# A change to a kernel

A Trainium2 kernel in raw Bass. Each change is traced through the code before it is run; then its result is given, and at the end why.

## The inputs

From the reference program:

~~~python
D_MODEL = 1024
BATCH = 1
SEQ = 256
DEPTH = 2
EPS = 1e-6
HEAD_DIM = 64
Q_BLOCK = 128
LRU_WIDTH = 512
LRU_BLOCKS = 8
LRU_BLOCK = LRU_WIDTH // LRU_BLOCKS
CONV_WIDTH = 4
LRU_C = 8.0
NSA_HEADS = 8
NSA_KV_GROUPS = 2
NSA_HPG = NSA_HEADS // NSA_KV_GROUPS
CMP_LEN = 32
CMP_STRIDE = 16
CMP_HIDDEN = 128
SLC_LEN = 64
SLC_TOPN = 8
WIN = 512
FORCE_SCORE = 1e4
DSA_HEADS = 16
DSA_KV_HEADS = 2
DSA_HPG = DSA_HEADS // DSA_KV_HEADS
IDX_HEADS = 8
IDX_DIM = 64
IDX_TOPK_MAX = 256
D_FF = -(-8 * D_MODEL // (3 * 256)) * 256
NSA_Q = NSA_HEADS * HEAD_DIM
NSA_KV = NSA_KV_GROUPS * HEAD_DIM
IN0_SIZES = (LRU_WIDTH, LRU_WIDTH, NSA_Q, NSA_KV, NSA_KV, NSA_KV, NSA_KV, NSA_KV, NSA_KV, NSA_HEADS * 3)
IN0 = sum(IN0_SIZES)
MIX0 = LRU_WIDTH + NSA_Q
IN1_SIZES = (DSA_HEADS * HEAD_DIM, DSA_KV_HEADS * HEAD_DIM, DSA_KV_HEADS * HEAD_DIM, IDX_HEADS * IDX_DIM, IDX_DIM, IDX_HEADS)
IN1 = sum(IN1_SIZES)
MIX1 = DSA_HEADS * HEAD_DIM
CTX_LEN = 256
GRID_W = 64
SGU_HEADS = 4
def setup_inputs(seed=0):
    out = dict(first_inputs(seed))
    for name, value in second_inputs(seed + 1).items():
        if name != "x":
            out[name + "_2"] = value
    return out
def setup_inputs(seed=0):
    import zlib
    import numpy as np
    out = dict(_drawn_inputs(seed))
    spreads = {}
    factors = {'l0_norm_mix': 3.662,
     'l0_norm_ffn': 3.116,
     'l0_mod_b': 3.351,
     'l0_conv_b': 5.316,
     'l0_lru_ba': 8.0,
     'l0_lru_bx': 8.0,
     'l0_cmp_pe_k': 6.521,
     'l0_cmp_w1_k': 2.673,
     'l1_norm_mix': 3.104,
     'l1_norm_ffn': 3.239,
     'l1_mod_b': 3.961,
     'ctx_2': 3.563,
     'b_ada_2': 4.067,
     'sgu_norm_2': 8.0,
     'b_sgu_2': 8.0,
     'q_lora_norm_2': 8.0,
     'kv_lora_norm_2': 8.0,
     'q_norm_2': 8.0,
     'k_norm_2': 8.0}
    for name, (base, spread) in spreads.items():
        noise = np.random.default_rng([zlib.crc32(name.encode()), seed]).standard_normal(out[name].shape)
        drawn = base * np.exp(spread * noise) if base else spread * noise
        out[name] = __import__('jax').numpy.asarray(drawn.astype(out[name].dtype))
    for name, factor in factors.items():
        out[name] = (out[name] * factor).astype(out[name].dtype)
    return out
~~~

## The kernel

This version passes the check below. Parts that the changes do not touch are left out, as marked.

~~~python
from collections import namedtuple
from contextlib import ExitStack
import numpy as np
import concourse.bass as bass
from concourse import mybir
F32 = mybir.dt.float32
ACT = mybir.ActivationFunctionType
ALU = mybir.AluOpType
X = mybir.AxisListType.X
P = 128
D = 1024
DC = D // P
# ... lines 13 to 54 left out
def ffn_pieces(layer):
    return [(kind, layer, s) for s in range(-(-F // 512)) for kind in ("wg", "wu", "wd")]
# ... lines 57 to 88 left out
def weight_pieces():
# ... lines 90 to 96 left out
    for layer in range(2):
# ... lines 98 to 103 left out
        for g in range(NG):
            out += [("moe", layer, kind, g, s) for kind in range(3) for s in range(4)]
    return out
def program(nc, A):
    ctx = ExitStack()
    with ctx:
# ... lines 110 to 127 left out
        scr = sb("scr", SCR)
# ... lines 129 to 166 left out
        slot_of, before, landed, count = [], [], [], [0] * max(MOE_SLOTS)
# ... lines 168 to 190 left out
        pe_to_dve, dve_read = sem("pe_to_dve"), sem("dve_read")
        pe_to_act, act_read = sem("pe_to_act"), sem("act_read")
        pe_phase, act_phase, dve_phase = sem("pe_phase"), sem("act_phase"), sem("dve_phase")
        dve_chain, act_chain = sem("dve_chain"), sem("act_chain")
# ... lines 195 to 348 left out
        def source(key):
            kind = key[0]
            def cols(w, o, n):
                return [((0, P), (0, DC * n), w[:, o:o + n].rearrange("(c p) n -> p c n", p=P))]
            if kind == "ada":
# ... lines 354 to 356 left out
            if kind == "in0":
                return cols(A["l0_w_in"], *in0_cols[key[1]])
            if kind == "in1":
                return cols(A["l1_w_in"], *in1_cols[key[1]])
            if kind == "in2":
                return cols(A["w_in_2"][key[1]], *in2_cols[key[2]])
            if kind == "lru":
# ... lines 364 to 369 left out
            if kind == "cmp":
                return [((0, P), (i * 2048, 2048), A[n].rearrange("(c p) n -> p c n", p=P))
                        for i, n in enumerate(("l0_cmp_w1_k", "l0_cmp_w1_v"))]
            if kind == "out":
# ... lines 374 to 383 left out
            if kind == "wg" or kind == "wu":
                n = min(512, F - key[2] * 512)
                return cols(A[f"l{key[1]}_ffn_{kind}"], key[2] * 512, n)
            if kind == "wd":
# ... lines 388 to 390 left out
            if kind == "mla":
# ... lines 392 to 396 left out
            if kind == "tab":
                return [((0, P), (0, C_CAUSAL), A["shape_tables"][:, 0:C_CAUSAL])]
            if kind == "moe":
                return [((0, P), (0, SLOT), moe_source(*key[1:]))]
            if kind == "out2":
# ... lines 402 to 404 left out
        def moe_source(layer, kind, group, s):
            w = A[("w_gate_2", "w_up_2", "w_down_2")[kind]][layer]
            if kind < 2:
# ... lines 408 to 514 left out
        def _(pe):
            n = {"dve": 0, "act": 0, "columns_read": 0, "jobs_read": 0, "piece": 0, "phase": 0, "ln": 0, "unit": 0, "ada": 0, "gu": 0,
                 "squares": 0, "x": 0, "h": 0, "fresh": False, "turned": 0, "from_act": 0, "from_dve": 0, "moe_bank": 0, "xs": 0,
                 "weights": 0, "spread": 0}
# ... lines 519 to 534 left out
            def barrier():
                n["phase"] += 1
                pe.drain().then_inc(pe_phase, 1)
# ... lines 538 to 568 left out
            def settle():
                while owed:
                    owed.pop(0)
                    pe.drain().then_inc(slots_released, 1)
# ... lines 573 to 1138 left out
                wr = v3(wrt, layer * P, DC, NE)
                b = bank_for_dve()
                for t in range(NT):
                    to_tok(b[:, t * NE:(t + 1) * NE], wr, 0, NE, t, h=mhT, signal=pe_to_dve if t else None)
                def turn_tokens(t):
                    for half in range(2):
                        b = bank_for_act()
                        for c in range(4):
                            turn(b[:, c * P:(c + 1) * P], mhT[:, half * 4 + c, t * P:(t + 1) * P],
                                 pe_to_act if c == 3 else None)
                turn_tokens(0)
                from_dve()
                b = bank_for_dve()
                for t in range(NT):
                    turn(b[0:NE, t * P:(t + 1) * P], aff[stream][:, t, :], pe_to_dve if t else None)
                turn_tokens(1)
                from_dve()
                b = bank_for_dve()
                for t in range(NT):
                    turn(b[:, t * NE:(t + 1) * NE], exs[2][:, t * P:(t + 1) * P],
                         pe_to_dve if t else None)
                n["from_dve"] += 1
                n["from_act"] += 1
            def experts(layer, streams):
                m = moe_buffers[layer]
                hidT, pgw, pgT, pm, xtok, xs, ys = m.hidT, m.pgw, m.pgT, m.pm, m.xtok, m.xs, m.ys
                ns = len(streams)
                groups = NG * layer
                halves_ = 2 * NG * layer
                bank_free = {b: None for b in range(4, 8)}
                def next_bank(consumed, value):
                    b = 4 + n["moe_bank"] % 4
                    n["moe_bank"] += 1
                    if bank_free[b] is not None:
                        pe.wait_ge(*bank_free[b])
                    bank_free[b] = (consumed, value)
                    return banks[b]
                def gather(g):
                    for s in streams:
                        for half in range(2):
                            n["xs"] += 1
                            b = next_bank(xs_ready, n["xs"])
                            for c in range(4):
                                cols = slice(256 * (2 * half + c // 2) + c % 2, 256 * (2 * half + c // 2 + 1), 2)
                                for t in range(NT):
                                    mm(b[:, c * P:(c + 1) * P], xtok[s][:, t, cols],
                                       pm[s][:, t, g * P:(g + 1) * P], start=(t == 0), stop=(t == 1),
                                       signal=gathered if t and c == 3 else None)
                def turn_weights(g):
                    for i, s in enumerate(streams):
                        n["xs"] += 1
                        b = next_bank(xs_ready, n["xs"])
                        pe.wait_ge(weights_ready, halves_ + g * ns + i + 1)
                        for t in range(NT):
                            turn(b[:, t * P:(t + 1) * P], pgw[s][:, t, :], weights_turned if t else None)
                    n["weights"] = n["xs"]
                def spread(g):
                    pe.wait_ge(y_read, groups + g + 1)
                    pe.wait_ge(xs_ready, n["weights"])
                    for s in streams:
                        for j in range(4):
                            n["spread"] += 1
                            b = next_bank(spread_added, n["spread"])
                            for i in range(2):
                                c = 2 * j + i
                                mm(b[:, i * T:(i + 1) * T], ys[s][:, c * P:(c + 1) * P], pgT[s],
                                   signal=spread_done if i else None)
                pe.wait_ge(dve_made_for_pe, n["from_dve"])
                pe.wait_ge(act_made_for_pe, n["from_act"])
                gather(0)
                for g in range(NG):
                    pe.wait_ge(xs_ready, n["xs"])
                    for kind in range(2):
                        for s4 in range(4):
                            w = use(("moe", layer, kind, g, s4)).rearrange("p (e s n) -> p e s n", e=GE, s=2)
                            for c2 in range(2):
                                c = 2 * s4 + c2
                                for i, s in enumerate(streams):
                                    for j in range(GE):
                                        last = c2 == 1 and i == ns - 1 and j == GE - 1
# ... lines 1219 to 1230 stand in the diff
                            turn(banks[2 * s][:, f * P:(f + 1) * P], hid[s][:, f * P:(f + 1) * P],
                                 hid_turned if f == 3 else None)
                    for b in range(4, 8):
                        if bank_free[b] is not None:
                            pe.wait_ge(*bank_free[b])
                        bank_free[b] = (y_read, groups + g + 1)
                    for f in range(4):
                        w = use(("moe", layer, 2, g, f)).rearrange("p (e n) -> p e n", e=GE)
                        for i, s in enumerate(streams):
                            if f == 0:
                                pe.wait_ge(hid_copied, halves_ + g * ns + i + 1)
                            for half in range(2):
                                for j in range(GE):
                                    last = half == 1 and i == ns - 1 and j == GE - 1
                                    mm(banks[4 + 2 * s + half][32 * j:32 * j + 32, :],
                                       hidT[s][:, f, 32 * j:32 * j + 32],
                                       w[:, j, half * 512:(half + 1) * 512], start=(f == 0), stop=(f == 3),
                                       signal=slots_released if last else None)
                    pe.drain().then_inc(y_ready, 1)
                spread(NG - 1)
            for layer in range(LAYERS):
                mixers(layer, 0)
                mixers(layer, 1)
                for s in ((0, 1) if layer == 0 else (1,)):
                    route(layer, s)
                experts(layer, (0, 1) if layer == 0 else (1,))
            for c in range(DC):
                b = banks[c // 2]
                pe.wait_ge(spread_added, n["spread"] - 3 + c // 2)
                for t in range(NT):
                    turn(b[:, (c % 2) * T + t * P:(c % 2) * T + (t + 1) * P],
                         xT[:, c, t * P:(t + 1) * P], pe_to_dve if c % 2 and t else None)
        @block.scalar
        def _(act):
            n = {"act": 0, "phase": 0, "ln": 0, "chain": 0, "gu": 0, "unit": 0, "from_dve": 0,
                 "x": 0, "xn": 0, "ada": 0, "from_pe": 0, "moe_bank": 0, "gathered": 0, "weights": 0}
            def barrier():
                n["phase"] += 1
                act.drain().then_inc(act_phase, 1)
                act.wait_ge(pe_phase, n["phase"])
                act.wait_ge(dve_phase, n["phase"])
            def link(ins):
                n["chain"] += 1
                ins.then_inc(act_chain, 1)
                act.wait_ge(act_chain, n["chain"])
            def job():
                k = n["act"]
                n["act"] += 1
                act.wait_ge(pe_to_act, k + 1)
                return banks[2 + k % 2]
            def from_dve():
                n["from_dve"] += 1
                act.wait_ge(dve_made_for_act, n["from_dve"])
            def preload(function):
                nc.scalar.activation(small[:, 118:119], ones[:, 0:1], function)
            def norm_sums(src, std_, sq, chunks=True):
                preload(ACT.Sqrt)
                for c in CHUNKS:
                    if chunks:
                        n["x"] += 1
                        act.wait_ge(x_ready, n["x"])
                    nc.scalar.activation(sq[:, c, :], src[:, c, :], ACT.Square).then_inc(squares_ready, 1)
                b = job()
                nc.scalar.activation(std_, b[:, 0:T], ACT.Sqrt, bias=eps, scale=1.0 / D).then_inc(act_read, 1)
                std_written.append(n["act"])
            def norm_shift(dst, xn_, B, scale=None):
                for c in range(DC):
                    n["xn"] += 1
                    act.wait_ge(xn_ready, n["xn"])
                    nc.scalar.activation(dst[:, c, :], xn_[:, c, :], ACT.Identity, bias=B(c),
                                         scale=scale(c) if scale else 1.0).then_inc(h_ready, 1)
            def norm(src, dst, xn_, B, std_, sq, chunks=True, scale=None):
                norm_sums(src, std_, sq, chunks)
                if B:
                    norm_shift(dst, xn_, B, scale)
            def ada_pieces(count):
                for _ in range(count):
                    k = n["ada"]
                    n["ada"] += 1
                    act.wait_ge(ada_rows, k + 1)
# ... lines 1311 to 1408 left out
            act.drain().then_inc(act_made_for_pe, 1)
# ... lines 1410 to 1428 left out
            for m in range(8):
                for k in (2 * m, 2 * m + 1) if m < 4 else ():
# ... lines 1431 to 1435 left out
                    act.drain().then_inc(act_made_for_dve, 1)
# ... lines 1437 to 1450 left out
            def mixers(layer, stream):
# ... lines 1452 to 1464 left out
                act.drain().then_inc(act_made_for_pe, 1)
# ... lines 1466 to 1468 left out
                if full_:
# ... lines 1470 to 1474 left out
                                         ACT.Gelu_apprx_tanh).then_inc(act_read, 1)
                    act.wait_ge(act_read, n["act"])
                    for t in range(NT):
                        nc.scalar.activation(qsq[:, 0, t, :], vg[:, t, :], ACT.Square,
                                             accum_out=ms[:, t:t + 1])
                    act.drain().then_inc(act_made_for_dve, 1)
                from_pe()
                for g in range(2):
                    b = banks[6 + g][:, :].rearrange("p (c t) -> p c t", c=2)
                    nc.scalar.activation(ksq[:, g], b, ACT.Square)
                    nc.scalar.activation(kTn[:, g::2, T * stream:T * stream + T], b, ACT.Identity,
                                         scale=vec("k_nope", layer))
                act.drain().then_inc(act_made_for_pe, 1)
                for t in range(NT):
                    b = job()
                    nc.scalar.copy(vv[:, 2 * stream + t, :], b[:, :]).then_inc(act_read, 1)
                if full_:
                    from_pe()
                    for g in range(2):
                        b = banks[4 + g][:, :].rearrange("p (c t) -> p c t", c=2)
                        nc.scalar.activation(qsq[:, g], b, ACT.Square)
                        nc.scalar.activation(qTn[:, g::2, :], b, ACT.Identity, scale=vec("q_nope", layer))
                    b = job()
                    b = b[:, :].rearrange("p (c t) -> p c t", c=2)
                    nc.scalar.activation(qrsq, b, ACT.Square)
                    nc.scalar.activation(qraw if stream else qTr, b, ACT.Identity,
                                         scale=vec("q_rope", layer)).then_inc(act_read, 1)
                    act.drain().then_inc(act_made_for_pe, 1)
                from_dve()
                if full_:
                    nc.scalar.activation(ms, ms, ACT.Sqrt)
                nc.scalar.activation(rk, rk, ACT.Sqrt)
                act.drain().then_inc(act_made_for_dve, 1)
                if full_:
                    from_dve()
                    nc.scalar.activation(rqs, rqs, ACT.Sqrt).then_inc(act_made_for_dve, 1)
                    units2 = mla_units()
                    nk = 2 * T if stream else T
                    def V2(i, b):
                        qt, c = units2[i]
                        return nc.scalar.copy(yT[:, 4 + 2 * c:6 + 2 * c, qt * P:(qt + 1) * P],
                                              b[:, 0:2 * P].rearrange("p (g t) -> p g t", g=2))
                    attention(len(units2), 1, pr2, pt2, lambda i: nk // P, V2)
                    n["x"] += DC
            def route(layer, stream):
                src = xT if stream else cT
                cond = 0 if stream else 1
                mxn, mhT, mstd, xtok = (moe_buffers[layer].mxn, moe_buffers[layer].mhT, moe_buffers[layer].mstd,
                                        moe_buffers[layer].xtok)
                from_dve()
                norm(src, mhT, mxn, lambda c: mod(2 + layer, 3, c, 1, cond), mstd, mhT, False)
                from_dve()
                scores = small[:, 128:160] if stream == 0 else small[:, 200:232]
                nc.scalar.activation(scores, scores, ACT.Exp).then_inc(act_made_for_dve, 1)
                for t in range(NT):
                    for half in range(2):
                        b = job()
                        nc.scalar.copy(xtok[stream][:, t, half * 512:(half + 1) * 512], b[:, :]).then_inc(act_read, 1)
                act.drain().then_inc(act_made_for_pe, 1)
            def experts(layer, streams):
                hidT, pgT, xs = moe_buffers[layer].hidT, moe_buffers[layer].pgT, moe_buffers[layer].xs
                ns = len(streams)
                groups = NG * layer
                halves_ = 2 * NG * layer
                def next_bank():
                    b = 4 + n["moe_bank"] % 4
                    n["moe_bank"] += 1
                    return banks[b]
                def take_gathered():
                    for s in streams:
                        for half in range(2):
                            n["gathered"] += 1
                            act.wait_ge(gathered, n["gathered"])
                            nc.scalar.copy(xs[s][:, 4 * half:4 * half + 4, :],
                                           next_bank()[:, :].rearrange("p (c t) -> p c t", c=4)).then_inc(xs_ready, 1)
                def take_weights():
                    for s in streams:
                        n["weights"] += 1
                        act.wait_ge(weights_turned, n["weights"])
                        nc.scalar.copy(pgT[s], next_bank()[:, 0:T]).then_inc(xs_ready, 1)
# ... lines 1555 to 1568 stand in the diff
                            .then_inc(hid_copied, 1)
                n["moe_bank"] += 4 * ns
            for layer in range(LAYERS):
                mixers(layer, 0)
                mixers(layer, 1)
                for s in ((0, 1) if layer == 0 else (1,)):
                    route(layer, s)
                experts(layer, (0, 1) if layer == 0 else (1,))
        @block.gpsimd
        def _(pool):
            n = {"unit": 0}
            def attention(N, segs, pr_, nb_of):
                for i in range(N):
                    u = n["unit"] + i
                    nk = nb_of(i) * P // segs
                    for g in range(2):
                        pool.wait_ge(inverse_ready, 2 * u + g + 1)
                        for s in range(segs):
                            p_ = pr_[:, u % 2, g, s * nk:(s + 1) * nk]
                            ins = nc.gpsimd.tensor_scalar(p_, p_, inverses[:, u % 2, g, s:s + 1], None, ALU.mult)
                        ins.then_inc(probs_ready, 1)
                n["unit"] += N
            units, units1, units2 = nsa_units(), dsa_units(), mla_units()
            attention(len(units), 2, pr, lambda i: 2 * (units[i][0] + 1))
            attention(len(units1), 2, pr1, lambda i: 2 * (units1[i][0] + 1))
            for keys_ in (T, 2 * T, 2 * T):
                attention(len(units2), 1, pr2, lambda i: keys_ // P)
        @block.vector
        def _(dve):
            n = {"dve": 0, "phase": 0, "ln": 0, "chain": 0, "gu": 0, "unit": 0, "from_act": 0, "acc": 0,
                 "ada": 0, "ada_first": 0, "groups": 0, "products": 0, "index": 0, "from_pe": 0, "moe_bank": 0,
                 "spread": 0}
            def barrier():
                n["phase"] += 1
                dve.drain().then_inc(dve_phase, 1)
                dve.wait_ge(pe_phase, n["phase"])
                dve.wait_ge(act_phase, n["phase"])
            def link(ins):
                n["chain"] += 1
                ins.then_inc(dve_chain, 1)
                dve.wait_ge(dve_chain, n["chain"])
            def job():
                k = n["dve"]
                n["dve"] += 1
                dve.wait_ge(pe_to_dve, k + 1)
                return banks[k % 2]
            def from_act():
                n["from_act"] += 1
                dve.wait_ge(act_made_for_dve, n["from_act"])
            tt, ts_, stt = nc.vector.tensor_tensor, nc.vector.tensor_scalar, nc.vector.scalar_tensor_tensor
            def bc(ap, axis, shape):
                return ap.unsqueeze(axis).to_broadcast(shape)
            def norm_root(std_):
                dve.wait_ge(act_read, std_written[n["ln"]])
                n["ln"] += 1
                link(nc.vector.reciprocal(std_, std_))
            def norm_scale(src, dst, xn_, std_, A_):
                for c in range(DC):
                    if A_ is None:
                        ins = tt(xn_[:, c, :], src[:, c, :], std_, ALU.mult)
                    else:
                        ins = stt(xn_[:, c, :], src[:, c, :], A_(c), std_, ALU.mult, ALU.mult)
                    if dst is not None:
                        ins.then_inc(xn_ready, 1)
            def norm(src, dst, xn_, std_, A_=None):
                norm_root(std_)
                norm_scale(src, dst, xn_, std_, A_)
            def residual(dst, gate):
                for c in CHUNKS:
                    n["acc"] += 1
                    dve.wait_ge(acc_ready, n["acc"])
                    ins = stt(dst[:, c, :], banks[4 + c // 2][:, (c % 2) * T:(c % 2 + 1) * T], gate(c),
                              dst[:, c, :], ALU.mult, ALU.add)
                    ins.then_inc(x_ready, 1)
            def ada_pieces(keys):
                for _, matrix, s in keys:
                    n["ada"] += 1
                    dve.wait_ge(ada_cols, n["ada"])
                    if matrix < 2:
                        src, dst = banks[3][:, 0:4], mods[:, MODO[matrix] + 4 * s:MODO[matrix] + 4 * s + 4]
# ... lines 1649 to 1758 left out
            dve.drain().then_inc(dve_made_for_pe, 1)
# ... lines 1760 to 1764 left out
            dve.drain().then_inc(dve_made_for_act, 1)
# ... lines 1766 to 1769 left out
            dve.drain().then_inc(dve_made_for_act, 1)
# ... lines 1771 to 1773 left out
            dve.drain().then_inc(dve_made_for_act, 1)
# ... lines 1775 to 1778 left out
            dve.drain().then_inc(dve_made_for_act, 1)
# ... lines 1780 to 1808 left out
            for kv in range(2):
# ... lines 1810 to 1819 left out
                dve.drain().then_inc(dve_made_for_pe, 1)
# ... lines 1821 to 1829 left out
            dve.drain().then_inc(dve_made_for_pe, 1)
# ... lines 1831 to 1833 left out
            dve.drain().then_inc(dve_chain, 1)
            n["chain"] += 1
            dve.wait_ge(dve_chain, n["chain"])
# ... lines 1837 to 1843 left out
            for t in range(NT):
# ... lines 1845 to 1852 left out
                dve.drain().then_inc(dve_made_for_act, 1)
# ... lines 1854 to 1863 left out
            dve.drain().then_inc(dve_made_for_pe, 1)
# ... lines 1865 to 1929 left out
            def mixers(layer, stream):
# ... lines 1931 to 1934 left out
                dve.drain().then_inc(dve_made_for_act, 1)
# ... lines 1936 to 1946 left out
                dve.drain().then_inc(dve_made_for_act, 1)
# ... lines 1948 to 1956 left out
                dve.drain().then_inc(dve_made_for_pe, 1)
# ... lines 1958 to 1962 left out
                if stream:
# ... lines 1964 to 1966 left out
                    dve.drain().then_inc(dve_chain, 1)
                    n["chain"] += 1
                    dve.wait_ge(dve_chain, n["chain"])
# ... lines 1970 to 1976 left out
                dve.drain().then_inc(dve_made_for_act, 1)
                if full_:
# ... lines 1979 to 1981 left out
                    dve.drain().then_inc(dve_made_for_pe, 1)
# ... lines 1983 to 1988 left out
                if full_:
# ... lines 1990 to 1993 left out
                    dve.drain().then_inc(dve_made_for_pe, 1)
# ... lines 1995 to 1998 left out
                    dve.drain().then_inc(dve_made_for_act, 1)
                keys = slice(T * stream, T * stream + T)
                for g in range(2):
                    b = job()
                    spread = b[:, :].rearrange("p (c t) -> p c t", c=2)
                    tt(kTn[:, g::2, keys], kTn[:, g::2, keys], spread, ALU.mult)
                    half = slice(g * HD, (g + 1) * HD)
                    tt(kTr[half, :, keys], bc(krg[half], 1, [HD, 2, T]), spread[half], ALU.mult)\
# ... lines 2007 to 2014 left out
                dve.drain().then_inc(dve_made_for_pe, 1)
# ... lines 2016 to 2021 left out
                dve.drain().then_inc(dve_chain, 1)
                n["chain"] += 1
                dve.wait_ge(dve_chain, n["chain"])
# ... lines 2025 to 2029 left out
                    dve.wait_ge(dve_read, n["dve"])
                    tt(qTr, ra, rb, ALU.add)
                dve.drain().then_inc(dve_made_for_pe, 1)
                for c in range(2):
                    b = job()
                    nc.vector.tensor_copy(yT[:, 2 + c, :], b[:, 0:T]).then_inc(dve_read, 1)
                units2 = mla_units()
                nk = 2 * T if stream else T
                def scale2(i, g):
                    qt, c = units2[i]
                    h = MH * qt + 2 * c + g
                    return neg_rqs[:, h:h + 1]
                attention(len(units2), 1, pt2, lambda i: nk // P, lambda i, nk: zero.to_broadcast([P, nk]), scale2,
                          -FLOOR, None)
                residual(src, lambda c: mod(2 + layer, 2, c, 1, cond))
            def route(layer, stream):
                src = xT if stream else cT
                cond = 0 if stream else 1
                m = moe_buffers[layer]
                mxn, mhT, mstd, pm = m.mxn, m.mhT, m.mstd, m.pm
                link(scale_cols(8, 2 + layer, 4, cond))
                dve.drain().then_inc(dve_made_for_act, 1)
                norm(src, mhT, mxn, mstd, lambda c: ac(8, c))
                share = aff[stream]
                m2 = small[:, 100:102]
                b = job()
                lg = b[:, 0:32].rearrange("p (t e) -> p t e", t=NT)
                link(nc.vector.tensor_reduce(m2, lg, X, ALU.max))
                tt(share, lg, bc(m2, 2, [P, NT, NE]), ALU.subtract).then_inc(dve_read, 1)
                dve.drain().then_inc(dve_made_for_act, 1)
                from_act()
                link(nc.vector.tensor_reduce(m2, share, X, ALU.add))
                link(nc.vector.reciprocal(m2, m2))
                tt(share, share, bc(m2, 2, [P, NT, NE]), ALU.mult).then_inc(dve_made_for_pe, 1)
                b = job()
                arow, wrow, prow, zrow = m.rows
                link(nc.vector.tensor_copy(arow, b[0:NE, 0:T]))
                nc.vector.memset(zrow, 0.0).then_inc(dve_read, 1)
                m8 = small[0:NE, 104:112]
                s_ = arow
                for r in range(CAP // 8):
                    link(nc.vector.max(m8, s_))
                    link(nc.vector.match_replace(wrow, m8, s_, -1.0))
                    s_ = wrow
                link(ts_(arow, wrow, 0.0, None, ALU.is_lt))
                link(nc.vector.tensor_tensor_scan(prow, arow, zrow, 0.0, ALU.add, ALU.add))
                tt(prow, prow, arow, ALU.mult).then_inc(dve_made_for_pe, 1)
                b = job()
                link(nc.vector.tensor_copy(small[:, 160:192], b[:, 0:32]))
                for t in range(NT):
                    one = pm[stream][:, t, :].rearrange("p (e s) -> p e s", e=NE)
                    ins = tt(one, bc(iota1, 1, [P, NE, CAP]), bc(place[:, t, :], 2, [P, NE, CAP]), ALU.is_equal)
                    ins.then_inc((dve_read, dve_made_for_pe)[t], 1)
            def experts(layer, streams):
                m = moe_buffers[layer]
                pgw, pm, ys = m.pgw, m.pm, m.ys
                ns = len(streams)
                groups = NG * layer
                halves_ = 2 * NG * layer
                def next_bank():
                    b = 4 + n["moe_bank"] % 4
                    n["moe_bank"] += 1
                    return banks[b]
                def weigh(g):
                    for s in streams:
                        for t in range(NT):
                            ins = tt(pgw[s][:, t, :].rearrange("p (e s) -> p e s", e=GE),
                                     pm[s][:, t, g * P:(g + 1) * P].rearrange("p (e s) -> p e s", e=GE),
                                     bc(aff[s][:, t, g * GE:(g + 1) * GE], 2, [P, GE, CAP]), ALU.mult)
                        ins.then_inc(weights_ready, 1)
                def add_spread(g):
                    for s in streams:
                        dst = (cT, xT)[s]
                        for j in range(4):
                            n["spread"] += 1
                            dve.wait_ge(spread_done, n["spread"])
                            b = next_bank()
                            for i in range(2):
                                c = 2 * j + i
                                ins = stt(dst[:, c, :], b[:, i * T:(i + 1) * T], mod(2 + layer, 5, c, 1, 1 - s),
                                          dst[:, c, :], ALU.mult, ALU.add)
# ... lines 2111 to 2125 stand in the diff
                            ins = nc.vector.tensor_copy(ys[s][:, half * 512:(half + 1) * 512],
                                                        banks[4 + 2 * s + half][:, :])
                    ins.then_inc(y_read, 1)
                add_spread(NG - 1)
            for layer in range(LAYERS):
                mixers(layer, 0)
                mixers(layer, 1)
                for s in ((0, 1) if layer == 0 else (1,)):
                    route(layer, s)
                experts(layer, (0, 1) if layer == 0 else (1,))
            for c in range(0, DC, 2):
                job()
                b = banks[c // 2]
                nc.vector.tensor_copy(
                    tok_in[:, :, c * P:(c + 2) * P].rearrange("p t (c q) -> p c t q", c=2),
                    b[:, :].rearrange("p (c t q) -> p c t q", c=2, t=NT)).then_inc(out_copied, 1)
INS = ["x", "c", "l0_norm_mix", "l0_norm_ffn", "l0_mod_w", "l0_mod_b", "l0_w_in", "l0_conv_w",
       "l0_conv_b", "l0_lru_wa", "l0_lru_ba", "l0_lru_wx", "l0_lru_bx", "l0_lru_lambda",
       "l0_cmp_pe_k", "l0_cmp_w1_k", "l0_cmp_w2_k", "l0_cmp_pe_v", "l0_cmp_w1_v", "l0_cmp_w2_v",
       "l0_w_out", "l0_ffn_wg", "l0_ffn_wu", "l0_ffn_wd", "l1_norm_mix", "l1_norm_ffn", "l1_mod_w",
       "l1_mod_b", "l1_w_in", "l1_w_out", "l1_ffn_wg", "l1_ffn_wu", "l1_ffn_wd", "final_norm", "c_2",
       "ctx_2", "c_ctx_2", "w_ada_2", "b_ada_2", "w_in_2", "sgu_norm_2", "w_sgu_2", "b_sgu_2",
       "q_lora_norm_2", "w_uq_2", "kv_lora_norm_2", "w_ukv_2", "q_norm_2", "k_norm_2", "w_out_2",
       "w_router_2", "w_gate_2", "w_up_2", "w_down_2"]
def shape_tables():
    tab = np.zeros((P, C_END), np.float64)
    n = np.arange(T)
    ang = 2 * np.pi * (np.outer(n, n) % T) / T
    dft = np.stack([np.cos(ang), np.sin(ang)], 1) / np.sqrt(T)
    tab[:, C_DFTN:C_DFTN + 1024] = dft.reshape(NT, P, 2 * T).transpose(1, 0, 2).reshape(P, -1)
    d = np.arange(64)
    angd = 2 * np.pi * (np.outer(d, d) % 64) / 64
    for g in range(2):
        o = g * 64
        tab[o:o + 64, C_DFTD + o:C_DFTD + o + 64] = np.cos(angd) / 8
        tab[o:o + 64, C_DFTD + P + o:C_DFTD + P + o + 64] = -np.sin(angd) / 8
    q = np.arange(P)
    tab[:, C_CAUSAL:C_CAUSAL + P] = np.where(q[None, :] > q[:, None], NEG, 0.0)
    blk = np.arange(32)
    for t in range(NT):
        seen = (blk[None, :] * CMP_STRIDE + CMP_LEN - 1 <= (t * P + q)[:, None]) & (blk[None, :] < NBLK)
        tab[:, C_CMP + t * 256:C_CMP + (t + 1) * 256] = np.tile(np.where(seen, 0.0, NEG), (1, 8))
    tab[:, C_IDENT:C_IDENT + P] = np.eye(P)
    tab[:, C_IOTA:C_IOTA + CAP] = np.arange(1, CAP + 1)
    freqs = (np.float32(10000.0) ** (-np.arange(16, dtype=np.float32) / np.float32(16))).astype(np.float32)
    tok = np.arange(T)
    for head in range(2):
        for rc, pos in enumerate((tok // 64, tok % 64)):
            a = (freqs[:, None] * pos[None, :].astype(np.float32)).astype(np.float64)
            for hf in range(2):
                o = head * 64 + rc * 32 + hf * 16
                tab[o:o + 16, C_ROPE:C_ROPE + T] = np.cos(a)
                tab[o:o + 16, C_ROPE + T:C_ROPE + 2 * T] = np.sin(a) * (1 if hf else -1)
    tab[np.arange(P), C_ROPE + 2 * T + (np.arange(P) ^ 16)] = 1
    return tab.astype(np.float32)
def kernel(**inputs):
    import concourse.bacc as bacc
    from concourse.bass_utils import run_bass_kernel_spmd
    nc = bacc.Bacc("TRN2", target_bir_lowering=False, num_devices=1,
                   dynamic_dma_scratch_size=1024)
    arrays, aps = {}, {}
    for name in INS:
        a = np.ascontiguousarray(inputs[name])
        arrays[f"in_{name}"] = a
        aps[name] = nc.dram_tensor(f"in_{name}", a.shape, mybir.dt.from_np(a.dtype), kind="ExternalInput").ap()
    table = shape_tables()
    arrays["shape_tables"] = table
    aps["shape_tables"] = nc.dram_tensor("shape_tables", table.shape, F32, kind="ExternalInput").ap()
    aps["out"] = nc.dram_tensor("out", (1, T, D), F32, kind="ExternalOutput").ap()
    program(nc, aps)
    r = run_bass_kernel_spmd(nc, [arrays], core_ids=[0])
    return r.results[0]["out"]
~~~

## The check

Each version is built for the chip and then run in the instruction-level simulator with its race detector on. The run must end, and the outputs must be finite and agree with the reference within bounds. A version can fail by a data race, a semaphore race, a deadlock, NaN or inf, wrong values, a read of memory that it has not written, or a refusal by the build. The simulator fills memory that was never written with NaN and refuses most reads of bytes that still belong to an earlier tile.

## Change 1, to the kernel above

~~~diff
--- before.py
+++ after.py
@@ -1219,12 +1219,13 @@
                                         mm(banks[2 * s + kind][32 * j:32 * j + 32, :],
                                            xs[s][:, c, 32 * j:32 * j + 32], w[:, j, c2, :], start=(c == 0),
                                            stop=(c == DC - 1), signal=slots_released if last else None)
+                        if kind == 0:
+                            if g:
+                                spread(g - 1)
+                            turn_weights(g)
                     pe.drain().then_inc(gu_done, 1)
-                    if g:
-                        spread(g - 1)
                     if g < NG - 1:
                         gather(g + 1)
-                    turn_weights(g)
                     for i, s in enumerate(streams):
                         pe.wait_ge(hid_ready, halves_ + g * ns + i + 1)
                         for f in range(4):
@@ -1555,14 +1556,14 @@
                 preload(ACT.Silu)
                 take_gathered()
                 for g in range(NG):
+                    if g:
+                        n["moe_bank"] += 4 * ns
+                    take_weights()
                     act.wait_ge(gu_done, groups + g + 1)
                     for s in streams:
                         nc.scalar.activation(hid[s], banks[2 * s][:, :], ACT.Silu).then_inc(hid_silu, 1)
-                    if g:
-                        n["moe_bank"] += 4 * ns
                     if g < NG - 1:
                         take_gathered()
-                    take_weights()
                     for i, s in enumerate(streams):
                         act.wait_ge(hid_turned, halves_ + g * ns + i + 1)
                         nc.scalar.copy(hidT[s], banks[2 * s][:, :].rearrange("p (a b) -> p a b", a=4))\
@@ -2111,15 +2112,15 @@
                             ins.then_inc(spread_added, 1)
                 n["moe_bank"] += 2 * ns
                 for g in range(NG):
+                    weigh(g)
+                    if g:
+                        add_spread(g - 1)
+                    n["moe_bank"] += ns
                     for i, s in enumerate(streams):
                         dve.wait_ge(hid_silu, halves_ + g * ns + i + 1)
                         tt(hid[s], hid[s], banks[2 * s + 1][:, :], ALU.mult).then_inc(hid_ready, 1)
-                    if g:
-                        add_spread(g - 1)
-                    weigh(g)
                     if g < NG - 1:
                         n["moe_bank"] += 2 * ns
-                    n["moe_bank"] += ns
                     dve.wait_ge(y_ready, groups + g + 1)
                     for s in streams:
                         for half in range(2):
~~~

### Trace

1. The diff, hunk by hunk.
 - PE: `spread(g - 1)` and `turn_weights(g)` move from after `gu_done` to between kind 0 and kind 1. Touched: banks 4-7, `xs_ready`, `spread_done`, `weights_turned`.
 - ACT: `n["moe_bank"] += 4 * ns` and `take_weights()` move ahead of `act.wait_ge(gu_done, ...)`. Touched: `pgT`, `xs_ready`.
 - DVE: `weigh(g)`, `add_spread(g - 1)` and `n["moe_bank"] += ns` move ahead of `dve.wait_ge(hid_silu, ...)`. Touched: `pgw`, `pm`, `aff`, `cT`/`xT`.

2. Do the three engines still name the same banks? Take ns = 2, counting from the start of `experts`.
 - PE: gather(0) takes 0-3, turn_weights(0) 4-5, gather(1) 6-9; at g=1 spread(0) takes 10-17, turn_weights(1) 18-19, gather(2) 20-23.
 - ACT: 0-3, 4-5, 6-9, skip 8, 18-19, 20-23.
 - DVE: skip 4, then 2, then 4 (now 10); at g=1 `add_spread(0)` takes 10-17, skip 2, skip 4.
 - In the last trip no gather follows, and spread(NG-1) matches ACT's final `+= 4 * ns`. The three agree; with ns = 1 the same sequence is halved.

3. Are the `xs_ready` values still right? PE numbers gather(0) 1-4, weights(0) 5-6, gather(1) 7-10. ACT increments in that order. The loop-top `pe.wait_ge(xs_ready, n["xs"])` at g=1 asks for 10, which ACT reaches after `gu_done` of g=0. `n["weights"]` is 6 when spread(0) runs, because turn_weights(1) comes later. This closes.

4. Can the new order deadlock? At g=1 spread(0) waits for `y_read` >= groups+1, which DVE gives at the end of trip 0. Its first four banks wait on `y_read`, the next four on `spread_added`. DVE runs `weigh(1)` and then `add_spread(0)`, neither needing `gu_done`. turn_weights(1) needs `weights_ready`, already given by `weigh(1)`. ACT waits for `weights_turned` before `gu_done`, and PE turns before it drains. At g=0 `weigh(0)` waits on nothing, so turn_weights(0) proceeds. No cycle appears.

5. Does ACT overwrite `pgT` while spread(g-1) reads it? `take_weights` waits for `weights_turned`, raised by a turn that PE issues after the spread's matmuls; the Trainium skill's TensorE page says matmuls start and complete in program order. That order covers the write. `xs` is still rewritten only after `gu_done`.

6. Does `weigh(g)` overwrite `pgw` before turn_weights(g-1) has read it? For g >= 1, DVE has passed `dve.wait_ge(y_ready, groups + g)`, from a PE drain later than that turn. It is held.

7. What orders the reads of `weigh(0)`? It reads `pm[s][:, t, 0:128]`. The writer is DVE itself, at the end of `route`: `ins = tt(one, ..., ALU.is_equal)`, then `ins.then_inc((dve_read, dve_made_for_pe)[t], 1)`. After that no DVE wait is printed: `experts` defines functions, runs `n["moe_bank"] += 2 * ns` and issues `weigh(0)`.
 - Formerly `dve.wait_ge(hid_silu, ...)` stood between. That chain is: pm write, `dve_made_for_pe`, PE's wait before `gather(0)`, `gu_done`, ACT, `hid_silu`. The move removes it at g=0.

8. Does same-engine order suffice? The Trainium skill's VectorE page says the DRAIN between ops does not make a same-engine read-after-write safe and that such a pair needs a semaphore. The kernel follows this, putting `link(...)` between dependent DVE ops.
 - Layer 0: `pm[0]` is covered by the later `link` waits in route(0, 1), but `pm[1]` is written by the last two route ops and read by the third and fourth ops of `weigh(0)`, unwaited.
 - Layer 1, streams (1,): the queue is pm t=0, pm t=1, weigh t=0, weigh t=1; each read is two instructions behind its write.
 - The increments exist, but DVE waits for neither before reading. The suspicion stands.

9. For g >= 1 the `pm` reads follow `hid_silu` and `y_ready` waits, so only trip 0 is exposed. `aff` was written before many links. Whether `pgw` shares bytes with a routing buffer is decided in lines left out.

10. Weighing: banks, counts and progress hold together. The unordered pair is present on every schedule: the `pm[1]` write in `route` against the read in `weigh(0)`, first met in layer 0. The values may even come out right, since instructions lie between, but a race detector should report the pair first. The forecast is a data race.

Verdict before the run: it fails with a data race (chance of passing: 8 in 100).

### Result

The version failed with a data race.

~~~text
RaceCondition: Single-core race (core 0)
READ(scr) without proper synchronization with prior op WRITE(scr) which is DVE instruction #1303, but this READ is only synchronized with DVE instructions through #1302.
Prior Instruction I-10510 : DVE TensorTensor wait:S[dve_chain]>=212 out=[dt.float32@scr_set+7168:[[22528, 128], [1, 512]]] in=[dt.float32@tab_set+256:[[288, 128], [0, 16], [1, 32]], dt.float32@small_set+160:[[256, 128], [1, 16], [0, 32]]] op=AluOpType.is_equal  update:S[dve_read]++1
Current Instruction I-10514 : DVE TensorTensor out=[dt.float32@scr_set+5376:[[22528, 128], [1, 128]]] in=[dt.float32@scr_set+7168:[[22528, 128], [1, 128]], dt.float32@small_set+200:[[256, 128], [1, 4], [0, 32]]] op=AluOpType.mult 
~~~

## Trying a fix

Steps 7 and 8 found this. I-10510, DVE #1303, is `route`'s `is_equal` write of `pm[1]` with t = 0; I-10514 is the third multiply of `weigh(0)`. A wait must cover both t writes; `dve_read` marks only t = 0, hence a drain counted on `dve_chain`.

~~~diff
--- before.py
+++ after.py
@@ -2112,4 +2112,7 @@
                             ins.then_inc(spread_added, 1)
                 n["moe_bank"] += 2 * ns
+                dve.drain().then_inc(dve_chain, 1)
+                n["chain"] += 1
+                dve.wait_ge(dve_chain, n["chain"])
                 for g in range(NG):
                     weigh(g)
~~~

The drain completes both `pm` writes before the wait lets `weigh(0)` start, in both layers. The count stays in step because `n["chain"]` rises with the semaphore, and the drain depends on no other engine, so no deadlock follows. Later trips already stand behind `y_ready`. The remaining risk is an overlap of `pgw` or `pgT` with a routing buffer in left-out lines; the waits in `route` on PE likely cover that. Chance of passing: 88 in 100.

The patched version passed the check.

The run bears out the missing order between `route`'s `pm` writes and `weigh(0)` as the fault that the check reports. The drain orders `weigh(0)` after all of DVE's earlier work, so the run does not show whether an unordered DVE pair existed besides these writes. The patched version was not run on a chip. The patch cures the fault: both writes are complete before `weigh(0)` reads, and the moved order stays. The forecast's remark on left-out lines is a guess, marked as such.

## Why change 1 failed

The deciding rule is on the Trainium skill's VectorE page: the DRAIN between DVE ops does not make a same-engine read after write safe, and AWS's compiler treats such a pair as needing a semaphore. The race detector reports the pair here although three DVE ops stand between the write and the read. Before the change, the `hid_silu` wait gave it across PE and ACT.

On a chip stale data is unlikely: the same page measured that one intervening DVE op removes the staleness, and every exposed pair here has at least one. Not run on a chip.

The trace in hindsight. Steps 7 and 8 decided it: they named the `pm[1]` write, the removed `hid_silu` chain and "the third and fourth ops of `weigh(0)`"; the message's read is that third op. The bank numbers (10-17, 18-19, 20-23) and `xs_ready` values (6, 10) recount correctly. Step 9 left open whether `pgw` shares bytes with a routing buffer, which rests on lines left out; the patched version keeps the moved order and adds only a drain and a wait on DVE's own work, so its pass shows that the check finds no conflict there with another engine. Its pass also supports the progress and bank claims of steps 2 to 6. Step 8 cites the VectorE page's semaphore rule without its statement that one intervening op removes the staleness.

To carry over. When work moves ahead of a cross-engine wait, check whether that wait was also the only thing ordering the engine's own earlier writes with the moved reads, above all on the first loop trip.
